# A change to a kernel

A Trainium2 kernel in raw Bass. Each change is traced through the code before it is run; then its result is given, and at the end why.

## The inputs

From the reference program:

~~~python
D_MODEL = 1024
BATCH = 1
SEQ = 512
DEPTH = 1
DEC_BATCH = 8
DEC_SEQ = 8
PAST_LEN = 4096
PAGE_SIZE = 128
N_META = 16
D_LRU = 1024
LRU_BLOCKS = 16
LRU_BW = D_LRU // LRU_BLOCKS
LRU_CONV = 4
LRU_C = 8.0
ML_HEADS = 4
D_ML = 1024
ML_DH = D_ML // ML_HEADS
MLSTM_CHUNK = 64
D_FF = 2816
FFN_CONV = 3
N_IN = D_LRU + 4 * D_ML + 2 * ML_HEADS + 2 * D_MODEL
EPS = 1e-6
kernel_name = "hawk_mlstm_parallel_gated_convffn_step"
~~~

The reference program's inputs, by name, type and shape:

~~~text
x_prompt: float32 [1, 512, 1024]
x_sample: float32 [8, 8, 1024]
state_lru_conv: float32 [1, 8, 3, 1024]
state_lru_h: float32 [1, 8, 1024]
state_mlstm_C: float32 [1, 8, 4, 256, 256]
state_mlstm_n: float32 [1, 8, 4, 256]
state_mlstm_m: float32 [1, 8, 4]
state_ffn_conv: float32 [1, 8, 2, 5632]
meta_tokens: float32 [16, 1024]
norm1_g: float32 [1, 1024]
w_in: float32 [1, 1024, 7176]
b_in: float32 [1, 7176]
lru_conv_w: float32 [1, 4, 1024]
lru_conv_b: float32 [1, 1024]
lru_w_r: float32 [1, 16, 64, 64]
lru_b_r: float32 [1, 1024]
lru_w_i: float32 [1, 16, 64, 64]
lru_b_i: float32 [1, 1024]
lru_lambda: float32 [1, 1024]
mlstm_head_g: float32 [1, 1024]
w_branch_a: float32 [1, 1024, 1024]
w_branch_b: float32 [1, 1024, 1024]
w_out: float32 [1, 1024, 1024]
norm2_g: float32 [1, 1024]
w_up: float32 [1, 1024, 5632]
ffn_conv_w: float32 [1, 3, 5632]
ffn_conv_b: float32 [1, 5632]
w_down: float32 [1, 2816, 1024]
final_g: float32 [1024]
~~~

## The kernel

This version passes the check below. Parts that the changes do not touch are left out, as marked.

~~~python
import numpy as np
import concourse.bass as bass
from concourse import mybir
from contextlib import ExitStack
F32 = mybir.dt.float32
F32R = mybir.dt.float32r
ALU = mybir.AluOpType
ACT = mybir.ActivationFunctionType
AX = mybir.AxisListType
ds = bass.ds
D = 1024
P = 128
KT = D // P
SEQ, META = 512, 16
TP = SEQ + META
NB, LS = 8, 8
T = TP + NB * LS
M0 = META - 2
HALF = M0 + 2 * P
BEGIN = 512 - HALF
HALF_D = T // 2
TD = T - META
TT = -(-T // P)
# ... lines 24 to 27 left out
LW, FW = 4, 3
FF = 2816
UPT = 2 * FF // P
HK = FF // P // 2
# ... lines 32 to 40 left out
COL_GA = COL_F + HEADS
COL_GB = COL_GA + D
C_N1, C_N2, C_BIN, C_BGA, C_BGB, C_CW, C_CB, C_BR, C_BI = 0, 8, 16, 56, 64, 72, 104, 112, 120
C_LAM, C_HG, C_H0 = 128, 136, 144
C_NS, C_FCB, C_FG = 256, 320, 364
# ... lines 46 to 48 left out
NROW = 15
COL_GROUPS = ((0, 8), (8, NROW))
ROWS = [128, 80, 116, 88, 44, 96, 96] + [88] * 8
B_GATE, B_U, B_GA, B_HEAD0, B_WA = 0, 1, 9, 17, 25
# ... lines 53 to 57 left out
B_HALF = 2 * HK + 8
B_END = B_FFN + 2 * B_HALF
# ... lines 60 to 67 stand in the diff
GATE_W = 32 + HEADS
def job(n):
    f, part = n % 8, n // 8
    return (f, 0, SPLIT) if part == 0 else (f, SPLIT, T)
PARTS = (1, 2, 0, 3)
TILES, T_NEXT = {}, T_HEAD0
for h_ in range(-1, HEADS):
    names = [("proj", h_ + 1, n_) for n_ in range(8)]
    for name_ in names:
        TILES[name_] = T_NEXT
        T_NEXT += 1
# ... lines 79 to 88 stand in the diff
UGR = LW - 1 + LS
UW = US + UGR * NB
UN = UW - (LW - 1)
UH = UN // 2
# ... lines 93 to 98 stand in the diff
TW = TT * P
PAIR = 2 * LS
# ... lines 101 to 113 left out
TB = 4 * T
SLOT = 4 * HK * P
WS = P + 16
# ... lines 117 to 122 left out
CV_N = SEQ + UG * NB
# ... lines 124 to 139 left out
        self.eng, self.sem, self.base, self.n = eng, sem, 0, 0
# ... lines 141 to 144 left out
    def wait(self):
        self.eng.wait_ge(self.sem, self.base + self.n)
# ... lines 147 to 166 left out
def hybrid_layer(nc, a, o):
    w_in, b_in = a["w_in"][0], a["b_in"][0]
    ctx = ExitStack()
    with ctx:
        base = 16512
        def sb(name, shape, off, dt=F32):
            return nc.alloc_sbuf_tensor_at(name, shape, dt, offset=base + off)
        def sem(name):
            return ctx.enter_context(nc.semaphore(name))
        o_a = 6 * SLOT
        o_c = o_a + 16 * TB + LINE
        o_b = o_c + 8 * TB
        o_h = o_b + 8 * TB
        o_p = o_h + 85568
        stage = sb("stage", [P, 2, HK * P], 0)
        whi = sb("whi", [P, 2, HK * P], 2 * SLOT, F32R)
        wlo = sb("wlo", [P, 2, HK * P], 4 * SLOT, F32R)
        def shifted(name, off):
            return sb(name, [P, 8 * T + 2], off, F32R)[:, 2:].rearrange("p (k t) -> p k t", t=T)
        def early(x, kk, t1):
            return bass.AP(x.tensor, x.offset + T * kk - 2, [x.ap[0], [1, t1 + 2]])
# ... lines 188 to 190 left out
        xh, xl = x_split[:, 0:8], x_split[:, 8:16]
        merged = sb("merged", [P, 8, T], o_c)
        hb = sb("hb", [P, 8, T], o_b)
        gs = sb("gate_scratch", [HEADS, 6, T], o_b)
        sq_tok = [sb(f"sq_tok{j}", [P, D], o_b + 4 * D * j) for j in range(2)]
# ... lines 196 to 204 stand in the diff
        def head_slot(name, shape, off):
            return [sb(f"{name}{s}", shape, o_h + SB * s + off) for s in range(2)]
# ... lines 207 to 265 left out
        pr = sb("product", [P, TD], o_c + 3 * TB + 8 * D)
        whi3 = sb("whi_third", [P, HK * P], o_p - 2 * SLOT - 64, F32R)
# ... lines 268 to 275 stand in the diff
        def gate_rows_of(ap, j):
            return bass.AP(ap.tensor, ap.offset + 32 * j, [ap.ap[0], [HEADS, 2], [1, HEADS]])
        def spaced(w):
            return w[:, 0:KT * WS].rearrange("p (k m) -> p k m", m=WS)[:, :, 0:P]
        def packed(ap):
            return ap.rearrange("p (k m) -> p k m", m=P)
# ... lines 282 to 289 left out
        cols = sb("cols", [P, NROW * P], o_p)
        r = o_p + 512 * NROW
        ident = sb("ident", [P, P], r)
        ones = sb("ones", [P, P], r + 512)
# ... lines 294 to 304 left out
        lam = [misc[:, 40 + 8 * n:48 + 8 * n] for n in range(6)]
# ... lines 306 to 319 left out
        ring = ctx.enter_context(nc.psum_tensor("ring", [P, 2, 2, 512], F32))
        bank = ctx.enter_context(nc.psum_tensor("bank", [P, 4, 512], F32))
        wide = [ring[:, s].rearrange("p h t -> p (h t)") for s in range(2)]
# ... lines 323 to 330 left out
        def bank2(s):
            return bank[:, 2 * s:2 * s + 2].rearrange("p h t -> p (h t)")
        def of(z, t0=0, t1=T):
            return z[:, BEGIN + t0:BEGIN + t1]
        def of_down(z, t0, t1=T):
# ... lines 336 to 341 stand in the diff
            return (m0, HALF), (HALF, T)
        def ffn_out(n):
# ... lines 344 to 349 left out
        w_loaded = [sem("w_loaded0"), sem("w_loaded1")]
        w_hi, w_lo = sem("w_hi"), sem("w_lo")
        tile_done, tile_evicted = sem("tile_done"), sem("tile_evicted")
        x_in = [sem(f"x_in{i}") for i in range(TT)]
# ... lines 354 to 362 stand in the diff
        lam_abs, lam_exp, gate_abs, gate_exp, gates_ready = (
            sem("lam_abs"), sem("lam_exp"), sem("gate_abs"), sem("gate_exp"), sem("gates_ready"))
# ... lines 365 to 404 left out
        act_step, dve_step, pool_step = sem("act_step"), sem("dve_step"), sem("pool_step")
# ... lines 406 to 411 left out
        def _(sp):
            def kview(w, kt_):
                return w.rearrange("(k p) m -> p k m", p=P)
            def load(b, slot, src, c0, k0=0, kn=KT):
                sp.dma_start(stage[:, slot, 0:kn * P].rearrange("p (k m) -> p k m", m=P),
                             src.rearrange("(k p) m -> p k m", p=P)[:, k0:k0 + kn, c0]
                             ).then_inc(w_loaded[slot], 16)
            def stream(b0, src, c0):
                def pair(i):
                    for j in range(2):
                        b = b0 + 2 * i + j
                        sp.wait_ge(w_lo, b - 1)
# ... lines 424 to 427 left out
            def load_tile(dst, sems, i):
                if i == 0:
                    sp.dma_start(dst[0:META, 0], meta).then_inc(sems[0], 16)
                    sp.dma_start(dst[META:P, 0], xp[0:P - META]).then_inc(sems[0], 16)
                elif i < TT - 1:
                    sp.dma_start(dst[:, i], xp[P * i - META:P * i - META + P]).then_inc(sems[i], 16)
# ... lines 434 to 444 stand in the diff
            load(2, 0, w_in, slice(P, 2 * P))
            sp.wait_ge(bd_zero, 1)
            for hf in range(2):
                lo_, hi_ = slice(BW * hf, BW * hf + BW), slice(BW - BW * hf, 2 * BW - BW * hf)
                wr, wi = (a[n][0].rearrange("(p two) c d -> two c p d", two=2)[hf] for n in ("lru_w_r", "lru_w_i"))
# ... lines 450 to 455 stand in the diff
                    (2, 64, aview(a["ffn_conv_b"][0])), (2, 108, aview(a["final_g"])),
                    (3, 0, a["ffn_conv_w"][0, 0:2].rearrange("j (f c) -> (j f) c", c=P)),
                    (4, 0, aview(a["ffn_conv_w"][0, 2])),
                    (5, 0, a["state_lru_conv"][0, 0:4].rearrange("b j (f c) -> (b j f) c", c=P)),
# ... lines 460 to 473 stand in the diff
                return D * (1 + part) + DH * h + P * j
            def main_load(g):
                b = B_U + g
                sp.wait_ge(w_lo, b - 1)
                if g < 16:
                    c0 = P * g if g < 8 else COL_GA + P * (g - 8)
                    load(b, b % 2, w_in, slice(c0, c0 + P))
                elif g < 24:
                    c0 = head_col(g - 16)
                    load(b, b % 2, w_in, slice(c0, c0 + P))
                else:
# ... lines 485 to 490 stand in the diff
                sp.dma_start(us[p % 2][BW:P, :], uc[0:BW, p]).then_inc(us_in[p % 2], 16)
# ... lines 492 to 521 left out
            def head_load(n):
                b = B_HEAD + n
                if n < 8 * HEADS:
                    c0 = head_col(n)
                else:
                    c0 = COL_GB + P * (n - 8 * HEADS)
# ... lines 528 to 688 left out
        def _(pool):
# ... lines 690 to 705 left out
            st.wait()
            for b in range(NB):
                c0 = 2 * PAIR * (b // 2) + PAIR + LS * (b % 2)
# ... lines 709 to 713 left out
            st.wait()
            for j in range(1, 4):
                st(pool.memset(mask[2 * PAIR * j:2 * PAIR * j + PAIR, 1, :], NEG))
            st.wait()
            def lo(b, slot, n):
                pool.wait_ge(w_hi, b)
                pool.tensor_tensor(spaced(wlo[:, slot]), packed(stage[:, slot, 0:n]), spaced(whi[:, slot]).bitcast(F32),
                                   ALU.subtract).then_inc(w_lo, 1)
            def los(b0, n, size):
# ... lines 723 to 750 stand in the diff
            st(pool.memset(vt[1][:, :, DH:VW], 1.0))
            st(pool.memset(q[0][:, :, 0:M0], 0.0))
            st.wait()
# ... lines 754 to 756 left out
            pool.wait_ge(w_lo, B_WB + 2)
            los(B_WB + 2, B_FFN - B_WB - 2, D)
            for i in range(2 * B_HALF):
                b = B_FFN + i
                w_, l_ = ffn_weight(i)
                pool.wait_ge(w_hi, b)
                if i % B_HALF < 2 * HK:
                    pool.tensor_tensor(spaced(l_), packed(stage[:, b % 2, 0:D]), spaced(w_).bitcast(F32), ALU.subtract
                                       ).then_inc(w_lo, 1)
                else:
                    pool.tensor_tensor(l_, stage[:, b % 2, :], w_.bitcast(F32), ALU.subtract).then_inc(w_lo, 1)
        @block.scalar
        def _(act):
            st = Chain(act, act_step)
            def hi(b, slot, n, t, loaded):
                act.wait_ge(w_loaded[slot], loaded)
                if t is not None:
                    act.wait_ge(tile_done, t)
                act.activation(spaced(whi[:, slot]), packed(stage[:, slot, 0:n]), ACT.Copy).then_inc(w_hi, 1)
            def loads_of(b):
                return 16 * ((b + 1) // 2)
# ... lines 778 to 791 left out
            for r0, src in ((72, a["lru_conv_w"][0].rearrange("j (f c) -> (j f) c", c=P)),
                            (104, aview(a["lru_conv_b"][0])), (112, aview(a["lru_b_r"][0])),
                            (120, aview(a["lru_b_i"][0]))):
                act.dma_start(rows[r0:r0 + src.shape[0], 0], src).then_inc(rows_in[0], 16)
            def square_tile(i):
                n = P if i < TT - 1 else LAST
                act.wait_ge(x_in[i], 32 if i in (0, TT - 1) else 16)
                if i:
                    st.wait()
                st(act.activation(sq_tok[0][0:n, :], x_tok[0:n, i], ACT.Square, accum_out=ss[0:n, i:i + 1]))
                st.wait()
            def rms_of(i):
                n = P if i < TT - 1 else LAST
                if i % 2:
                    act.wait_ge(x_sq, i // 2 + 1)
                act.activation(rms[0:n, i:i + 1], ss[0:n, i:i + 1], ACT.Sqrt, scale=1.0 / D,
                               bias=eps[0:n]).then_inc(rms_done, 1)
# ... lines 809 to 832 stand in the diff
            act.activation(cols[:, C_N1:C_N1 + 8], ring_bank(3)[:, 0:8], ACT.Copy).then_inc(tile_evicted, 1)
# ... lines 834 to 870 stand in the diff
                return ap.rearrange("p (h t) -> p h t", h=2)
            def lru_sigmoids(p):
                if p:
# ... lines 874 to 882 left out
                st.wait()
                st(act.activation(th[p % 2][:, :], rg[:, :], ACT.Tanh, scale=negc[:, p:p + 1]))
            def lru_decay(p):
                act.activation(u[:, p, 0:UN], rg[:, :], ACT.Exp, scale=negc[:, p:p + 1]).then_inc(lru_exp, 1)
            def lru_root(p):
                act.wait_ge(lru_q, p + 1)
                act.activation(th[p % 2][:, :], th[p % 2][:, :], ACT.Sqrt, scale=-1.0).then_inc(lru_sq, 1)
# ... lines 890 to 895 left out
            def lru_period(g):
                for p in range(8):
                    if LRU_EXP[p] == g:
                        lru_decay(p)
                if g == LRU_EXP[7]:
                    act.wait_ge(gate_abs, 1)
                    act.activation(gs[:, 2, :], gs[:, 2, :], ACT.Exp, scale=-1.0).then_inc(gate_exp, 1)
                for p in range(8):
                    if LRU_ROOT[p] == g:
                        lru_root(p)
                for p in range(8):
                    if LRU_TURN[p] == g:
                        lru_sigmoids(p)
                for p in range(8):
                    if LRU_SPLIT[p] == g:
# ... lines 911 to 917 stand in the diff
                act.wait_ge(tile_evicted, t)
                act.activation(u[:, g, US:UW].rearrange("p (b l) -> p b l", l=UGR)[:, :, LW - 1:],
                               of(z, TP).rearrange("p (b l) -> p b l", l=LS), ACT.Identity, bias=bias
# ... lines 921 to 927 left out
            def project(n):
                h, part, j = n // 8, PARTS[n % 8 // 2], n % 2
# ... lines 930 to 940 left out
                bias = cols[:, C_BIN + 8 * (part + 1) + 2 * h + j:][:, 0:1]
                if part == 1 + 1 and h >= 2:
                    act.wait_ge(c_out[6 + j], 16 * (h - 1))
                if part in (1, 2):
# ... lines 945 to 948 left out
                    act.activation(late_pairs(dst[:, j, N0:TW]), grouped(of(z, N0), PAIR),
                                   ACT.Identity, bias=bias).then_inc(tile_evicted, 1)
# ... lines 951 to 954 left out
            def spread(h):
# ... lines 956 to 958 left out
                for c in range(TT):
                    wc = wt[s][:, P * c:P * c + P]
                    act.activation(wc, wc, ACT.Exp, bias=gT[:, 4 * c + h:4 * c + h + 1]).then_inc(w_done, 1)
                act.wait_ge(eg_in[s], 16 * (h // 2 + 1))
                act.activation(ebcs[s][:, :], ebcs[s][:, :], ACT.Exp).then_inc(e_done, 1)
            def gate_evict():
                act.wait_ge(gate_rows_in, 48)
                act.wait_ge(gate_summed, 1)
# ... lines 967 to 976 stand in the diff
                if g < 8:
                    evict_u(g)
                elif g < 16:
                    f = g - 8
                    if f == 0:
                        act.wait_ge(x_spill, 16)
# ... lines 983 to 985 left out
                elif g == 24:
                    act.wait_ge(lc_done, 1)
                    st(act.activation(conv_out[:, :], bank2(0)[0:27, :], ACT.Copy))
                    act.activation(h_out[:, :], bank2(1)[0:72, 0:P], ACT.Copy).then_inc(lc_ready, 1)
            act.wait_ge(gt_done, 1)
            act.activation(guard, bank[:, 3, 0:4 * TT], ACT.Exp, scale=-1.0).then_inc(guard_ready, 1)
# ... lines 992 to 1139 left out
        def _(dve):
            st = Chain(dve, dve_step)
            stt, ts, tt, cpy = dve.scalar_tensor_tensor, dve.tensor_scalar, dve.tensor_tensor, dve.tensor_copy
            def mul_add(out, in0, scalar, in1, op0=ALU.mult, op1=ALU.add):
                return stt(out=out, in0=in0, scalar=scalar, in1=in1, op0=op0, op1=op1)
            def square_tile(i, count):
                n = P if i < TT - 1 else LAST
                dve.wait_ge(x_in[i], 16 if i < TT - 1 else 32)
                dve.wait_ge(const_done, 2)
                if count:
                    dve.wait_ge(x_sq, count)
                stt(out=sq_tok[1][0:n, :], in0=x_tok[0:n, i], scalar=1.0, in1=x_tok[0:n, i], op0=ALU.mult,
                    op1=ALU.mult, accum_out=ss[0:n, i:i + 1]).then_inc(x_sq, 1)
            def rms_diag(i, roots):
                n = P if i < TT - 1 else LAST
# ... lines 1155 to 1204 stand in the diff
                st.link(dve.reciprocal(z2, z))
                st.link(tt(z, y, z2, ALU.mult))
# ... lines 1207 to 1215 left out
            dve.wait_ge(tile_evicted, T_COLS2 + 1)
            st(ts(qb, cols[:, C_BIN + 8:C_BIN + 16], 1.0 / 16, None, ALU.mult))
            for g in range(2):
                hist = cols[:, C_LC[g]:C_LC[g] + 96].rearrange("p (b l f) -> p f b l", l=LW - 1, f=8)
                for b in range(4):
                    q0 = US + UGR * (4 * g + b)
                    st(cpy(u[:, :, q0:q0 + LW - 1], hist[:, :, b, :]))
# ... lines 1223 to 1231 stand in the diff
                st.link(ts(lam[4], L_, -1.0, 0.0, ALU.mult, ALU.max))
                st.link(tt(lam[4], lam[4], lam[1], ALU.add))
# ... lines 1234 to 1240 stand in the diff
                st(cpy(ulast[:, f, :].rearrange("p (n l) -> p n l", l=LW - 1),
                       u[:, f, US - UGR:UW].rearrange("p (n l) -> p n l", l=UGR)[:, :, LS:]))
# ... lines 1243 to 1245 left out
                mul_add(uc[:, f], u[:, f, LW - 1:UW], w[LW - 1], uc[:, f]).then_inc(conv_done, 1)
# ... lines 1247 to 1317 left out
            def gates_inter():
                A, M = yy, s4
# ... lines 1320 to 1677 left out
        def _(pe):
            def begin(t):
                if not isinstance(t, int) or t >= 2:
                    pe.wait_ge(tile_evicted, t - 1)
            def split_product(z, slot, kn, xh_, xl_, wait_k=None, ks=None, weight=None, m0=0):
                wh, wl = weight or (whi[:, slot], wlo[:, slot])
                for kk in ks or range(kn):
                    if wait_k:
                        wait_k(kk)
                    for m, (w, x) in enumerate(((wh, xh_), (wh, xl_), (wl, xh_))):
                        for t0, t1 in halves(m0):
                            x_ = x[:, kk, t0:t1] if t0 else early(x, kk, t1)
# ... lines 1690 to 1701 stand in the diff
            pe.transpose(ring_bank(3)[:, 0:8], rows[0:8, 0, :], ident[0:8, 0:8]).then_inc(tile_done, 1)
            def keep_clock(count):
# ... lines 1704 to 1712 stand in the diff
                f, t0, t1 = job(n)
                for i in tiles:
                    m = P if i < TT - 1 else LAST
                    pe.wait_ge(x_in[i], 32 if i in (0, TT - 1) else 16)
# ... lines 1717 to 1733 stand in the diff
                        last = pe.matmul(bank[32 * j:32 * j + 32, 2 + hf, 0:T // 2], gate_w[:, kk, :],
                                         x_raw[:, kk, T // 2 * hf:T // 2 * hf + T // 2], start=kk < 4, stop=kk >= 4,
                                         tile_position=(0, 32 * j), skip_group_check=True)
                last.then_inc(gate_psum, 1)
            def gate_sums():
                pe.wait_ge(gate_sel_ready, 1)
                pe.wait_ge(gate_scaled, 1)
                for hf in range(2):
# ... lines 1742 to 1750 stand in the diff
                    pe.wait_ge(tile_evicted, T_COLS + 1)
                turn(n, [0])
            for n in range(4):
                turn(n, [1]).then_inc(tile_done, 1)
            def rms_rows(part):
# ... lines 1756 to 1768 stand in the diff
                turn(n, tiles).then_inc(tile_done, 1)
            def late_turn(n):
# ... lines 1771 to 1800 stand in the diff
                if p:
# ... lines 1802 to 1808 stand in the diff
                        for hf in range(2):
                            last = pe.matmul(bank[:, 2 * g + hf, 0:UH], bd[g][:, p, :], uc[:, p, UH * hf:UH * hf + UH],
# ... lines 1811 to 1814 left out
                A, B = slice(0, BW), slice(BW, P)
                for hf in range(2):
                    c_ = slice(UH * hf, UH * hf + UH)
                    for g, k_, m_ in ((0, A, A), (0, B, B), (1, A, B), (1, B, A)):
                        x_ = us[p % 2][k_, c_] if g else uc[k_, p, c_]
# ... lines 1820 to 1832 stand in the diff
                    pe.wait_ge(w_lo, b + 1)
# ... lines 1834 to 1837 left out
                m0 = 0 if h < HEADS and PARTS[n // 2] in (1, 2) else M0
                last = split_product(wide[proj_slot(h, n)], b % 2, KT, xh, xl, ks=ks, m0=m0)
                if ks[-1] == KT - 1:
                    last.then_inc(tile_done, 1)
# ... lines 1842 to 2101 left out
~~~

## The check

Each version is built for the chip and then run in the instruction-level simulator with its race detector on. The run must end, and the outputs must be finite and agree with the reference within bounds. A version can fail by a data race, a semaphore race, a deadlock, NaN or inf, wrong values, a read of memory that it has not written, or a refusal by the build. The simulator fills memory that was never written with NaN and refuses most reads of bytes that still belong to an earlier tile.

## Change 1, to the kernel above

~~~diff
--- before.py
+++ after.py
@@ -60,8 +60,10 @@
 T_COLS = 0
 T_XN = 1
 XN = 16
-T_COLS2 = T_XN + XN
-T_U = T_COLS2 + 2
+RAW = 3
+T_RAW = T_XN + XN
+T_COLS2 = T_RAW + 2
+T_U = T_COLS2
 T_GA = T_U + 8
 T_HEAD0 = T_GA + 8
 SPLIT = 2 * P
@@ -79,10 +81,10 @@
     if h_ < 0:
         T_WA = T_NEXT
         T_NEXT += 8
-LRU_TURN = (3, 6, 9, 11, 13, 15, 17, 19)
-LRU_EXP = (4, 7, 10, 12, 14, 16, 18, 20)
-LRU_ROOT = (5, 8, 12, 14, 16, 18, 21, 21)
-LRU_SPLIT = (6, 9, 13, 15, 17, 19, 22, 23)
+LRU_TURN = (5, 7, 9, 11, 13, 15, 17, 19)
+LRU_EXP = (6, 8, 10, 12, 14, 16, 18, 20)
+LRU_ROOT = (8, 10, 12, 14, 16, 18, 21, 21)
+LRU_SPLIT = (9, 11, 13, 15, 17, 19, 22, 23)
 LRU_SWAP = (0, 6, 7, 9, 12, 14, 16, 18)
 U0 = LW - 1
 US = U0 + TP
@@ -93,6 +95,8 @@
 def proj_slot(h, n):
     return TILES["proj", h, n] % 2 if h else (T_HEAD0 + n) % 2
 def main_tile(g):
+    if g < 2:
+        return T_RAW + g
     if g < 16:
         return T_U + g
     return TILES["proj", 0, g - 16] if g < 24 else T_WA + g - 24
@@ -196,9 +200,9 @@
         resid = sb("resid", [P, 8, T], o_b)
         x_raw = sb("x_raw", [P, 8, T], o_c)
         diag = [sb(f"rms_diag{i}", [P, P], o_b + 8 * D + 512 * i) for i in range(TT)]
-        xn_full = [sb(f"xn_full{i}", [P, T - SPLIT], o_b + 8 * D + 512 * TT + 4 * (T - SPLIT) * i) for i in range(6)]
-        assert 8 * D + 512 * TT + 24 * (T - SPLIT) <= 8 * TB
+        assert 8 * D + 512 * TT <= 8 * TB
         x_tok = sb("x_tok", [P, TT, D], o_h)
+        xn = sb("xn", [P, 8, T], o_h)
         rrow = sb("rms_row", [P, T], o_h + 4 * D * TT)
         SB = 6 * TB + 10272 + 384
         assert 4 * D * TT + TB <= SB
@@ -268,8 +272,8 @@
         wlo3 = sb("wlo_third", [P, HK * P], o_p - SLOT - 64, F32R)
         assert r + 72 * UPT <= o_p - 2 * SLOT - 64
         gate_in_w = stage[:, 0, D + 296:D + 296 + 8 * KT].rearrange("p (k c) -> p k c", c=8)
-        gate_w = sb("gate_w", [P, KT, 32], o_p - 2 * SLOT - 64)
-        gate_sel = sb("gate_sel", [P, GATE_W], o_p - SLOT - 64)
+        gate_w = sb("gate_w", [P, KT, 32], o_b + 8 * D + 512 * TT)
+        gate_sel = sb("gate_sel", [P, GATE_W], o_b + 8 * D + 512 * TT + 128 * KT)
         gate_z = sb("gate_z", [P, T], o_b + 7 * TB)
         def by_halves(ap):
             return ap.rearrange("p (h t) -> p h t", h=2)
@@ -336,6 +340,10 @@
             return z[:, 512 - HALF_D + t0:512 - HALF_D + t1]
         def of_first(z, t0=0, t1=T):
             return z[:, SPLIT + t0:SPLIT + t1]
+        def z_raw(g):
+            return bank2(g)[:, SPLIT - BEGIN:] if g < 2 else wide[(T_U + g) % 2]
+        def spread_bank(part):
+            return ring[:, (T_U + 3) % 2, part]
         def ring_bank(n):
             return ring[:, n % 4 // 2, n % 2]
         def halves(m0):
@@ -354,9 +362,11 @@
         rows_in = [sem("rows_in0"), sem("rows_in1")]
         gate_rows_in, x2_in = sem("gate_in"), sem("x2_in")
         const_done, xn_hi = sem("const_done"), sem("xn_hi")
-        n1_in, gate_w_in, raw_done, diag_done, rb_psum, rb_ready, xn_lo, xn_lo_b, x_spill = (
-            sem("n1_in"), sem("gate_w_in"), sem("raw_done"), sem("diag_done"), sem("rb_psum"), sem("rb_ready"),
+        n1_in, gate_w_in, diag_done, rb_psum, rb_ready, xn_lo, xn_lo_b, x_spill = (
+            sem("n1_in"), sem("gate_w_in"), sem("diag_done"), sem("rb_psum"), sem("rb_ready"),
             sem("xn_lo"), sem("xn_lo_b"), sem("x_spill"))
+        xr_hi, xr_lo, xr_scaled, xn_scaled, x_used, u_ready = (
+            sem("xr_hi"), sem("xr_lo"), sem("xr_scaled"), sem("xn_scaled"), sem("x_used"), sem("u_ready"))
         rms_done, x_sq = sem("rms_done"), sem("x_sq")
         gate_sel_ready, gate_psum, gate_scaled, gate_summed, gate_evicted = (
             sem("gate_sel_ready"), sem("gate_psum"), sem("gate_scaled"), sem("gate_summed"), sem("gate_evicted"))
@@ -434,11 +444,13 @@
                 else:
                     sp.dma_start(dst[0:TAIL, i], xp[SEQ - TAIL:SEQ]).then_inc(sems[i], 16)
                     sp.dma_start(dst[TAIL:LAST, i], xs).then_inc(sems[i], 16)
-            for i in range(TT):
+            for i in range(2):
+                load_tile(x_tok, x_in, i)
+            load(1, 1, w_in, slice(0, P))
+            for i in range(2, TT):
                 load_tile(x_tok, x_in, i)
             sp.dma_start(gate_in_w, w_in.rearrange("(k p) m -> p k m", p=P)[:, :, COL_I:COL_I + 2 * HEADS]
                          ).then_inc(gate_w_in, 16)
-            load(1, 1, w_in, slice(0, P))
             def params(arrived, group):
                 for rtile, r0, src in group:
                     sp.dma_start(rows[r0:r0 + src.shape[0], rtile], src).then_inc(arrived, 16)
@@ -450,6 +462,8 @@
                 sp.dma_start(bd[0][lo_, :, lo_], wr).then_inc(bd_in, 16)
                 sp.dma_start(bd[1][lo_, 0:1, lo_], wi[:, 0:1]).then_inc(bd_in, 16)
                 sp.dma_start(bd[1][hi_, 1:8, lo_], wi[:, 1:8]).then_inc(bd_in, 16)
+            sp.wait_ge(w_lo, 1)
+            load(3, 1, w_in, slice(2 * P, 3 * P))
             params(rows_in[1], ((1, 0, aview(a["lru_lambda"][0])), (1, 8, aview(a["mlstm_head_g"][0])),
                     (1, 16, a["state_lru_h"][0].rearrange("b (f c) -> (b f) c", c=P)),
                     (2, 0, a["state_mlstm_n"][0].rearrange("b h (i c) -> (b h i) c", c=P)),
@@ -460,14 +474,12 @@
                     (6, 0, a["state_lru_conv"][0, 4:8].rearrange("b j (f c) -> (b j f) c", c=P))))
             sp.dma_start(rows[0:2 * UPT, 7:7 + NB],
                          a["state_ffn_conv"][0].rearrange("b j (f c) -> (j f) b c", c=P)).then_inc(rows_in[1], 16)
-            sp.wait_ge(w_lo, 2)
-            load(3, 1, w_in, slice(2 * P, 3 * P))
             sp.wait_ge(const_done, 2)
             sp.dma_start(gbias[:, 0:1], b_in[COL_I:COL_F].rearrange("(h o) -> h o", o=1)).then_inc(gate_rows_in, 16)
             sp.dma_start(gbias[:, 1:2], b_in[COL_F:COL_GA].rearrange("(h o) -> h o", o=1)).then_inc(gate_rows_in, 16)
             with nc.allow_non_contiguous_dma(reason="32 single values"):
                 sp.dma_start(mst, a["state_mlstm_m"][0].rearrange("b h -> h b")).then_inc(gate_rows_in, 16)
-            sp.wait_ge(raw_done, XN)
+            sp.wait_ge(tile_evicted, T_XN + XN)
             sp.dma_start(xdram, flat(x_raw[:, :, :])).then_inc(x_spill, 16)
             def head_col(n):
                 h, part, j = n // 8, PARTS[n % 8 // 2], n % 2
@@ -485,6 +497,8 @@
                     load(b, b % 2, a["w_branch_a"][0], slice(P * (g - 24), P * (g - 24) + P))
             def swap_halves(p):
                 sp.wait_ge(conv_done, p + 1)
+                if p <= 1:
+                    sp.wait_ge(xn_lo, 2)
                 if p >= 3:
                     sp.wait_ge(lru_ps, p - 1)
                 sp.dma_start(us[p % 2][0:BW, :], uc[BW:P, p]).then_inc(us_in[p % 2], 16)
@@ -723,28 +737,30 @@
                 with pool.Fori(0, n // 2) as i:
                     for j in range(2):
                         lo(b0 + 2 * i + j, (b0 + j) % 2, size)
-            def xn_low(n):
-                f, t0, t1 = job(n)
-                pool.wait_ge(xn_hi, n + 1)
-                pool.tensor_tensor(xl[:, f, t0:t1], xn_full[n % 6][:, 0:t1 - t0], xh[:, f, t0:t1].bitcast(F32),
-                                   ALU.subtract).then_inc(xn_lo, 1)
-            xn_low(0)
-            xn_low(1)
+            lo(1, 1, D)
             pool.wait_ge(gate_w_in, 16)
             pool.wait_ge(tile_evicted, T_COLS + 1)
             pool.tensor_tensor(gate_w[:, :, 0:2 * HEADS], gate_in_w,
                                cols[:, C_N1:C_N1 + KT].rearrange("p (k o) -> p k o", o=1).to_broadcast([P, KT, 2 * HEADS]),
                                ALU.mult).then_inc(w_lo, 1)
-            for n in range(2, 8):
-                xn_low(n)
             sel_ = gate_sel[:, :]
             sel = bass.AP(sel_.tensor, sel_.offset, [sel_.ap[0], [32, 2], [1, HEADS]])
             st.link(pool.tensor_tensor(sel, gate_rows_of(ident[:, :], 0), gate_rows_of(ident[:, :], 1), ALU.add))
             st.link(pool.tensor_tensor(sel, sel, gate_rows_of(ident[:, :], 2), ALU.add))
             pool.tensor_tensor(sel, sel, gate_rows_of(ident[:, :], 3), ALU.add).then_inc(gate_sel_ready, 1)
-            pool.wait_ge(w_lo, 2)
             lo(2, 0, D)
-            los(3, B_WA + 5, D)
+            pool.wait_ge(w_hi, 3)
+            pool.tensor_tensor(spaced(wlo3), packed(stage[:, 1, 0:D]), spaced(whi3).bitcast(F32), ALU.subtract
+                               ).then_inc(w_lo, 1)
+            pool.wait_ge(tile_evicted, T_XN + XN)
+            pool.wait_ge(rb_ready, 2)
+            for f in range(5, 8):
+                pool.tensor_tensor(xn[:, f], x_raw[:, f], rrow[:, :], ALU.mult).then_inc(xr_scaled, 1)
+            lo(4, 0, D)
+            for f in range(2):
+                pool.wait_ge(xn_hi, f + 1)
+                pool.tensor_tensor(xl[:, f], xn[:, f], xh[:, f].bitcast(F32), ALU.subtract).then_inc(xn_lo, 1)
+            los(5, B_WA + 3, D)
             pool.wait_ge(lru_h, 8)
             pool.wait_ge(lru_ps, 8)
             st(pool.memset(vt[0][:, :, DH:VW], 1.0))
@@ -809,24 +825,45 @@
             def raw_copy(n):
                 f, t0, t1 = job(n)
                 act.wait_ge(tile_done, T_XN + n + 1)
-                act.activation(x_raw[:, f, t0:t1], ring_bank(n)[:, 0:t1 - t0], ACT.Copy).then_inc(raw_done, 1)
+                act.wait_ge(tile_evicted, T_XN + n)
+                act.activation(x_raw[:, f, t0:t1], ring_bank(n)[:, 0:t1 - t0], ACT.Copy).then_inc(tile_evicted, 1)
             def row_copy(part):
                 t0, t1 = (0, SPLIT) if part == 0 else (SPLIT, T)
                 act.wait_ge(rb_psum, part + 1)
-                act.activation(rrow[:, t0:t1], bank[:, 3 - part, 0:t1 - t0], ACT.Copy).then_inc(rb_ready, 1)
-            def xn_high(n):
+                act.activation(rrow[:, t0:t1], spread_bank(part)[:, 0:t1 - t0], ACT.Copy).then_inc(rb_ready, 1)
+            def raw_high(n):
                 f, t0, t1 = job(n)
                 act.wait_ge(tile_evicted, T_XN + n + 1)
-                act.activation(xh[:, f, t0:t1], xn_full[n % 6][:, 0:t1 - t0], ACT.Copy).then_inc(xn_hi, 1)
-            def columns(t, m0, m1):
+                act.activation(xh[:, f, t0:t1], x_raw[:, f, t0:t1], ACT.Copy, scale=cols[:, C_N1 + f:C_N1 + f + 1]
+                               ).then_inc(xr_hi, 1)
+            def xn_high(f):
+                if f < 6:
+                    act.wait_ge(x_used, f + 2)
+                else:
+                    act.wait_ge(tile_done, T_U + 3)
+                if f < 5:
+                    act.wait_ge(xn_scaled, f + 1)
+                    act.activation(xh[:, f], xn[:, f], ACT.Copy).then_inc(xn_hi, 1)
+                else:
+                    act.wait_ge(xr_scaled, f - 4)
+                    act.activation(xh[:, f], xn[:, f], ACT.Copy, scale=cols[:, C_N1 + f:C_N1 + f + 1]).then_inc(xn_hi, 1)
+            def columns(n, z):
+                t, (m0, m1) = T_COLS2 + n, COL_GROUPS[n]
+                act.wait_ge(tile_evicted, t)
                 act.wait_ge(tile_done, t + 1)
                 for m in range(m0, m1):
-                    ins = act.activation(cols[:, P * m:P * m + ROWS[m]],
-                                         wide[t % 2][:, P * (m - m0):P * (m - m0) + ROWS[m]], ACT.Copy)
+                    ins = act.activation(cols[:, P * m:P * m + ROWS[m]], z[:, P * (m - m0):P * (m - m0) + ROWS[m]], ACT.Copy)
                     if m < m1 - 1:
                         st(ins)
                     else:
                         ins.then_inc(tile_evicted, 1)
+            def add_bias(g):
+                bias = cols[:, C_BIN + g:C_BIN + g + 1]
+                act.wait_ge(tile_evicted, (T_RAW if g < 2 else T_U) + g + 1)
+                prompt = u[:, g, U0:US]
+                sample = u[:, g, US:UW].rearrange("p (b l) -> p b l", l=UGR)[:, :, LW - 1:]
+                st(act.activation(prompt, prompt, ACT.Identity, bias=bias))
+                act.activation(sample, sample, ACT.Identity, bias=bias).then_inc(u_ready, 1)
             square_tile(0)
             rms_of(0)
             act.wait_ge(tile_done, T_COLS + 1)
@@ -834,37 +871,27 @@
             for n in range(4):
                 raw_copy(n)
             rms_of(1)
+            hi(1, 1, D, None, 16)
+            for n in range(8):
+                raw_high(n)
+            square_tile(2)
+            for n in range(8, 12):
+                raw_copy(n)
+            raw_high(8)
+            raw_high(9)
+            hi(2, 0, D, None, loads_of(2))
+            for n in range(10, XN):
+                raw_high(n)
+            act.wait_ge(w_loaded[1], loads_of(3))
+            act.activation(spaced(whi3), packed(stage[:, 1, 0:D]), ACT.Copy).then_inc(w_hi, 1)
+            square_tile(4)
+            for i in range(2, TT):
+                rms_of(i)
             row_copy(0)
-            square_tile(2)
-            rms_of(2)
-            for n in range(2):
-                xn_high(n)
-                raw_copy(n + 4)
-            square_tile(4)
-            rms_of(4)
-            rms_of(3)
-            for n in (2, 3):
-                xn_high(n)
-                raw_copy(n + 4)
-            hi(1, 1, D, None, 16)
             row_copy(1)
-            xn_high(4)
-            xn_high(5)
-            raw_copy(8)
-            raw_copy(9)
-            xn_high(6)
-            xn_high(7)
-            raw_copy(10)
-            raw_copy(11)
-            for n in range(8, 12):
-                xn_high(n)
-                raw_copy(n + 4)
-            for n in range(12, XN):
-                xn_high(n)
-            hi(2, 0, D, None, loads_of(2))
-            for n in range(2):
-                act.wait_ge(tile_evicted, T_COLS2 + n)
-                columns(T_COLS2 + n, *COL_GROUPS[n])
+            hi(4, 0, D, T_RAW + 2, loads_of(4))
+            columns(0, wide[(T_U + 3) % 2])
+            columns(1, bank2(0))
             act.wait_ge(lam_abs, 1)
             act.activation(lam[0], lam[0], ACT.Exp, scale=-1.0).then_inc(lam_exp, 1)
             def hu(ap):
@@ -911,7 +938,7 @@
                         lru_split(p)
             def evict_u(g):
                 t = T_U + g
-                z = bank2(0)[:, SPLIT - BEGIN:] if g == 0 else wide[t % 2]
+                z = wide[t % 2]
                 bias = cols[:, C_BIN + g:C_BIN + g + 1]
                 act.wait_ge(tile_done, t + 1)
                 st(act.activation(u[:, g, U0:US], of(z, 0, TP), ACT.Identity, bias=bias))
@@ -967,10 +994,16 @@
                 st(act.activation(by_halves(gs[:, 0, :]), bank[0:HEADS, 2:4, 0:T // 2], ACT.Identity, bias=gbias[:, 0:1]))
                 act.activation(by_halves(gs[:, 1, :]), bank[32:32 + HEADS, 2:4, 0:T // 2], ACT.Copy
                                ).then_inc(gate_evicted, 1)
-            for g in range(31):
-                if g:
-                    lru_period(g)
-                if g == 2:
+            for f in range(4):
+                xn_high(f)
+            hi(5, 1, D, T_RAW + 1, loads_of(5))
+            for f in range(4, 8):
+                xn_high(f)
+            for g in range(RAW):
+                add_bias(g)
+            for g in range(RAW, 31):
+                lru_period(g)
+                if g == 4:
                     gate_evict()
                 main_hi(g)
                 t = main_tile(g)
@@ -1155,50 +1188,65 @@
                 dve.wait_ge(rms_done, roots)
                 st.link(dve.reciprocal(rms[0:n, i:i + 1], rms[0:n, i:i + 1]))
                 ts(diag[i][0:n, 0:n], ident[0:n, 0:n], rms[0:n, i:i + 1], None, ALU.mult).then_inc(diag_done, 1)
-            def xn_scaled(n):
+            def raw_copy(n):
                 f, t0, t1 = job(n)
-                dve.wait_ge(rb_ready, n // 8 + 1)
-                dve.wait_ge(raw_done, n + 1)
-                if 6 <= n < 14:
-                    dve.wait_ge(xn_lo, n - 5)
-                elif n >= 14:
-                    dve.wait_ge(xn_lo_b, n - 13)
-                mul_add(xn_full[n % 6][:, 0:t1 - t0], ring_bank(n)[:, 0:t1 - t0], cols[:, C_N1 + f:C_N1 + f + 1],
-                        rrow[:, t0:t1], ALU.mult, ALU.mult).then_inc(tile_evicted, 1)
-            def xn_low(n):
+                dve.wait_ge(tile_done, T_XN + n + 1)
+                dve.wait_ge(tile_evicted, T_XN + n)
+                cpy(x_raw[:, f, t0:t1], ring_bank(n)[:, 0:t1 - t0]).then_inc(tile_evicted, 1)
+            def raw_low(n):
                 f, t0, t1 = job(n)
-                dve.wait_ge(xn_hi, n + 1)
-                tt(xl[:, f, t0:t1], xn_full[n % 6][:, 0:t1 - t0], xh[:, f, t0:t1].bitcast(F32), ALU.subtract
-                   ).then_inc(xn_lo_b, 1)
+                dve.wait_ge(xr_hi, n + 1)
+                mul_add(xl[:, f, t0:t1], x_raw[:, f, t0:t1], cols[:, C_N1 + f:C_N1 + f + 1], xh[:, f, t0:t1].bitcast(F32),
+                        ALU.mult, ALU.subtract).then_inc(xr_lo, 1)
+            def u_scaled(g):
+                t = (T_RAW if g < 2 else T_U) + g
+                z = z_raw(g)
+                dve.wait_ge(tile_done, t + 1)
+                dve.wait_ge(tile_evicted, t)
+                st(tt(u[:, g, U0:US], of(z, 0, TP), rrow[:, 0:TP], ALU.mult))
+                st.wait()
+                tt(u[:, g, US:UW].rearrange("p (b l) -> p b l", l=UGR)[:, :, LW - 1:],
+                   of(z, TP).rearrange("p (b l) -> p b l", l=LS), rrow[:, TP:T].rearrange("p (b l) -> p b l", l=LS),
+                   ALU.mult).then_inc(tile_evicted, 1)
+            def xn_low(f):
+                dve.wait_ge(xn_hi, f + 1)
+                if f < 5:
+                    tt(xl[:, f], xn[:, f], xh[:, f].bitcast(F32), ALU.subtract).then_inc(xn_lo_b, 1)
+                else:
+                    mul_add(xl[:, f], xn[:, f], cols[:, C_N1 + f:C_N1 + f + 1], xh[:, f].bitcast(F32),
+                            ALU.mult, ALU.subtract).then_inc(xn_lo_b, 1)
             st.link(dve.memset(bd[0][:, :, :], 0.0))
             dve.memset(bd[1][:, :, :], 0.0).then_inc(bd_zero, 1)
             dve.wait_ge(const_done, 2)
             rms_diag(0, 1)
             square_tile(1, 0)
+            for n in range(4, 8):
+                raw_copy(n)
             rms_diag(1, 2)
-            dve.wait_ge(tile_evicted, T_XN)
-            for n in range(4):
-                xn_scaled(n)
+            for n in range(8):
+                raw_low(n)
             square_tile(3, 1)
-            rms_diag(2, 3)
-            rms_diag(3, 5)
-            rms_diag(4, 5)
-            for n in range(4, 8):
-                xn_scaled(n)
-            dve.wait_ge(w_hi, 1)
-            dve.wait_ge(w_lo, 1)
-            tt(spaced(wlo[:, 1]), packed(stage[:, 1, 0:D]), spaced(whi[:, 1]).bitcast(F32), ALU.subtract).then_inc(w_lo, 1)
-            xn_scaled(8)
-            xn_scaled(9)
-            xn_low(8)
-            xn_scaled(10)
-            xn_low(9)
-            xn_scaled(11)
-            for n in range(10, 14):
-                xn_low(n)
-                xn_scaled(n + 2)
-            for n in (14, 15):
-                xn_low(n)
+            for n in range(12, XN):
+                raw_copy(n)
+                if n > 13:
+                    raw_low(n - 6)
+            for n in range(10, XN):
+                raw_low(n)
+            for i in range(2, TT):
+                rms_diag(i, i + 1)
+            dve.wait_ge(rb_ready, 2)
+            u_scaled(0)
+            u_scaled(1)
+            for f in range(5):
+                mul_add(xn[:, f], x_raw[:, f], cols[:, C_N1 + f:C_N1 + f + 1], rrow[:, :], ALU.mult, ALU.mult
+                        ).then_inc(xn_scaled, 1)
+            u_scaled(2)
+            xn_low(2)
+            xn_low(3)
+            dve.wait_ge(gate_psum, 1)
+            tt(by_halves(gate_z[:, :]), bank[:, 2:4, 0:T // 2], by_halves(rrow[:, :]), ALU.mult).then_inc(gate_scaled, 1)
+            for f in range(4, 8):
+                xn_low(f)
             st(dve.memset(u[:, :, 0:LW - 1], 0.0))
             def log1p_first(y, z, z2, p):
                 st.link(ts(z, y, 2.0, None, ALU.add))
@@ -1223,9 +1271,6 @@
             def lru_rates():
                 L_ = cols[:, C_LAM:C_LAM + 8]
                 mul_add(lam[0], L_, -1.0, L_, ALU.mult, ALU.max).then_inc(lam_abs, 1)
-                dve.wait_ge(gate_psum, 1)
-                dve.wait_ge(rb_ready, 2)
-                tt(by_halves(gate_z[:, :]), bank[:, 2:4, 0:T // 2], by_halves(rrow[:, :]), ALU.mult).then_inc(gate_scaled, 1)
                 dve.wait_ge(lam_exp, 1)
                 log1p_first(*lam[0:4])
                 log1p_rest(*lam[0:4])
@@ -1234,7 +1279,10 @@
                 ts(negc, lam[4], -LRU_C, None, ALU.mult).then_inc(negc_ready, 1)
                 st(cpy(nst[:, 1:NS, :], cols[:, C_NS:C_NS + 64].rearrange("p (b n) -> p b n", n=8)))
             def conv(f):
-                dve.wait_ge(tile_evicted, T_U + 1 + f)
+                if f < RAW:
+                    dve.wait_ge(u_ready, f + 1)
+                else:
+                    dve.wait_ge(tile_evicted, T_U + 1 + f)
                 if f == 0:
                     st.wait()
                 w = [cols[:, C_CW + 8 * m + f:C_CW + 8 * m + f + 1] for m in range(LW)]
@@ -1690,12 +1738,9 @@
                             last = pe.matmul(of(z, t0 or -2, t1), w[:, kk * WS:kk * WS + P], x_,
                                              start=kk == 0 and m == 0, stop=kk == kn - 1 and m == 2)
                 return last
-            def gemm(b, t, bslot, tslot, kn, xh_, xl_, wait_k=None, m0=M0, free=None):
+            def gemm(b, t, bslot, tslot, kn, xh_, xl_, wait_k=None, m0=M0):
                 pe.wait_ge(w_lo, b + 1)
-                if free is None:
-                    begin(t)
-                else:
-                    pe.wait_ge(tile_evicted, free)
+                begin(t)
                 split_product(wide[tslot], bslot, kn, xh_, xl_, wait_k, m0=m0).then_inc(tile_done, 1)
             pe.wait_ge(const_done, 2)
             pe.wait_ge(n1_in, 16)
@@ -1704,9 +1749,9 @@
                 for _ in range(count):
                     pe.transpose(bank[:, 0, 0:P], ident[:, :], ident[:, :])
             keep_clock(10)
-            def row_transposes(t, m0, m1):
+            def row_transposes(z, m0, m1):
                 for m in range(m0, m1):
-                    last = pe.transpose(wide[t % 2][:, P * (m - m0):P * (m - m0) + ROWS[m]],
+                    last = pe.transpose(z[:, P * (m - m0):P * (m - m0) + ROWS[m]],
                                         rows[0:ROWS[m], m, :], ident[0:ROWS[m], 0:ROWS[m]])
                 last.then_inc(tile_done, 1)
             def turn(n, tiles):
@@ -1717,17 +1762,18 @@
                     last = pe.transpose(ring_bank(n)[:, P * i - t0:P * i - t0 + m], x_tok[0:m, i, P * f:P * f + P],
                                         ident[0:m, 0:m])
                 return last
-            def part_step(z, M, step, wh, wl, kk, part):
-                f, t0, t1 = job(8 * part + kk)
-                pe.wait_ge(xn_lo_b if part else xn_lo, kk + 1)
-                for m, (w, x) in enumerate(((wh, xh), (wh, xl), (wl, xh))):
-                    last = pe.matmul(of_first(z, t0, t1)[0:M], w[:, step * kk:step * kk + M], x[:, f, t0:t1],
+            def raw_step(g, part, kk):
+                n = 8 * part + kk
+                f, t0, t1 = job(n)
+                slot = (B_U + g) % 2
+                pe.wait_ge(w_lo, 3 if g else 1)
+                pe.wait_ge(xr_lo, n + 1)
+                for m, (w, x) in enumerate(((whi, xh), (whi, xl), (wlo, xh))):
+                    last = pe.matmul(of_first(bank2(g), t0, t1), w[:, slot, WS * kk:WS * kk + P], x[:, f, t0:t1],
                                      start=kk == 0 and m == 0, stop=kk == KT - 1 and m == 2)
                 return last
             def gate_products():
-                pe.wait_ge(w_lo, 1)
-                pe.wait_ge(raw_done, XN)
-                pe.wait_ge(rb_ready, 2)
+                pe.wait_ge(tile_evicted, T_RAW + 2)
                 for hf in range(2):
                     for kk in range(KT):
                         j = kk % 4
@@ -1742,9 +1788,6 @@
                     last = pe.matmul(bank[0:GATE_W, 2 + hf, 0:T // 2], gate_sel[:, :],
                                      gate_z[:, T // 2 * hf:T // 2 * hf + T // 2], start=True, stop=True)
                 last.then_inc(gate_summed, 1)
-            def first_step(part, kk):
-                pe.wait_ge(w_lo, 2)
-                return part_step(bank2(0), P, WS, whi[:, 1], wlo[:, 1], kk, part)
             for n in range(4):
                 if n == 3:
                     keep_clock(4)
@@ -1756,13 +1799,10 @@
                 tiles = range(2) if part == 0 else range(2, TT)
                 for i in tiles:
                     m = P if i < TT - 1 else LAST
-                    if i == 1:
-                        keep_clock(5)
                     pe.wait_ge(diag_done, i + 1)
-                    last = pe.matmul(bank[:, 3 - part, P * (i - tiles[0]):P * (i - tiles[0]) + m], ones[0:m, :],
+                    last = pe.matmul(spread_bank(part)[:, P * (i - tiles[0]):P * (i - tiles[0]) + m], ones[0:m, :],
                                      diag[i][0:m, 0:m], start=i == tiles[0], stop=True, skip_group_check=True)
                 last.then_inc(rb_psum, 1)
-            rms_rows(0)
             keep_clock(6)
             def next_turn(n, tiles):
                 pe.wait_ge(tile_evicted, T_XN + n - 3)
@@ -1771,30 +1811,41 @@
                 next_turn(n, range(2, TT))
             for n in range(4, 8):
                 next_turn(n, range(2))
-            keep_clock(10)
-            rms_rows(1)
+            keep_clock(12)
+            for kk in range(4):
+                raw_step(0, 0, kk)
             for n in range(8, 12):
                 late_turn(n)
-            first_step(0, 0)
-            first_step(0, 1)
-            late_turn(12)
-            first_step(0, 2)
-            first_step(0, 3)
-            late_turn(13)
-            first_step(0, 4)
-            first_step(0, 5)
-            late_turn(14)
-            first_step(0, 6)
-            first_step(0, 7)
-            late_turn(15)
-            for kk in range(7):
-                first_step(1, kk)
-            pe.wait_ge(rows_in[0], 16 * 7)
-            pe.wait_ge(rows_in[1], 16 * 11)
-            pe.wait_ge(tile_evicted, T_COLS2)
-            for n in range(2):
-                row_transposes(T_COLS2 + n, *COL_GROUPS[n])
-            first_step(1, 7).then_inc(tile_done, 1)
+            for kk in range(4, 8):
+                raw_step(0, 0, kk)
+            for n in range(12, 16):
+                late_turn(n)
+            for kk in range(4):
+                raw_step(0, 1, kk)
+            for kk in range(4):
+                raw_step(1, 0, 2 * kk)
+                raw_step(1, 0, 2 * kk + 1)
+                last = raw_step(0, 1, 4 + kk)
+            last.then_inc(tile_done, 1)
+            for kk in range(8):
+                last = raw_step(1, 1, kk)
+            last.then_inc(tile_done, 1)
+            pe.wait_ge(w_lo, 4)
+            pe.wait_ge(tile_evicted, T_XN + XN)
+            for kk in range(KT):
+                last = split_product(wide[(T_U + 2) % 2], None, KT, xh, xl, ks=[kk], weight=(whi3[:, :], wlo3[:, :]), m0=0)
+                last.then_inc(x_used if kk < KT - 1 else tile_done, 1)
+                if kk == 0:
+                    rms_rows(0)
+                    rms_rows(1)
+                elif kk == 4:
+                    pe.wait_ge(rows_in[0], 16 * 7)
+                    pe.wait_ge(rows_in[1], 16 * 11)
+                    pe.wait_ge(rb_ready, 2)
+                    row_transposes(wide[(T_U + 3) % 2], *COL_GROUPS[0])
+                elif kk == 6:
+                    pe.wait_ge(tile_evicted, T_RAW + 1)
+                    row_transposes(bank2(0), *COL_GROUPS[1])
             gate_products()
             def lru_gates(p):
                 pe.wait_ge(conv_done, p + 1)
@@ -1802,7 +1853,7 @@
                     pe.wait_ge(lru_sig, p)
                 else:
                     pe.wait_ge(bd_in, 96)
-                    pe.wait_ge(tile_evicted, T_U + 1)
+                    pe.wait_ge(tile_evicted, T_COLS2 + 2)
                     pe.wait_ge(gate_evicted, 1)
                 if p == 0:
                     for g in range(2):
@@ -1820,13 +1871,18 @@
                         last = pe.matmul(bank[m_, 2 * g + hf, 0:UH], bd[g][k_, p, m_], x_, start=True, stop=True,
                                          tile_position=(k_.start, m_.start), skip_group_check=True)
                 last.then_inc(lru_ps, 1)
-            for g in range(1, 16):
+            def xn_split(kk):
+                if kk < 2:
+                    pe.wait_ge(xn_lo, kk + 1)
+                else:
+                    pe.wait_ge(xn_lo_b, kk - 1)
+            for g in range(RAW, 16):
                 if g in LRU_TURN:
                     lru_gates(LRU_TURN.index(g))
-                elif g == 2:
+                elif g == 4:
                     gate_sums()
-                gemm(B_U + g, T_U + g, (B_U + g) % 2, (T_U + g) % 2, KT, xh, xl, m0=0 if g < 8 else M0,
-                     free=T_COLS2 + 2 if g == 1 else None)
+                gemm(B_U + g, T_U + g, (B_U + g) % 2, (T_U + g) % 2, KT, xh, xl, xn_split if g == RAW else None,
+                     m0=0 if g < 8 else M0)
             def fill(h, n, ks=range(KT)):
                 b, t = (B_HEAD if h else B_HEAD0) + 8 * h + n, TILES["proj", h, n]
                 if ks[0] == 0:
~~~

### Trace

1. Hunks in order.
 - Constants: RAW=3, T_RAW=17, T_COLS2=T_U=19; the LRU tables move; `main_tile` maps g<2 to tiles 17 and 18.
 - Layout: `xn_full` goes; `xn` lies over `x_tok` at o_h; `gate_w` and `gate_sel` move into o_b.
 - Views: `z_raw` and `spread_bank`. Semaphores: `xr_hi`, `xr_lo`, `xr_scaled`, `xn_scaled`, `x_used`, `u_ready`; `raw_done` goes.
 - SP: weight loads 1 and 3 come earlier, the spill waits on `tile_evicted`, `us` gets a wait on `xn_lo`.
 - Pool: `lo(1)`, the gate weights, `lo(2)`, the third weight slot, xn 5..7, xl 0..1.
 - ACT: `raw_high`, new `xn_high`, `columns`, `add_bias`; the order is rewritten, and `xn_high` now stands just before the g loop.
 - DVE: `raw_copy`, `raw_low`, `u_scaled`, `xn_low`; the gate scaling leaves `lru_rates`; `conv` waits on `u_ready`.
 - PE: raw steps for g=0,1, the g=2 product from `whi3`/`wlo3`, transposes inside it, a main loop from g=3.

2. Tile numbers. With T_U = T_COLS2, do two tiles share a number? PE increments `tile_done` to 1 (first columns), to 17 (16 turns), 18 and 19 (raw g=0 and 1), 20 at kk=4, 21 at kk=6, and 22 at kk=7 of g=2. g=2 has t=T_U+2=21, so its wait is 22. g=3 has t=22. The two column tiles take 19 and 20, the numbers that g=0 and 1 would have had, but those use 17 and 18. No clash.

3. `tile_evicted` comes from two engines. `raw_copy` waits for T_XN+n before its increment: ACT n=0..3, DVE 4..7, ACT 8..11, DVE 12..15, ending at 17. `u_scaled(0)` waits 17 and gives 18, `u_scaled(1)` gives 19, `columns` give 20 and 21, `u_scaled(2)` waits 21 and gives 22. `add_bias(2)` waits 22 before ACT evicts g=3. The chain is total, so no wait can be met by another increment.

4. Weight counts. Pool gives `w_lo` 1 (b=1), 2 (gate_w), 3 (b=2), 4 (third slot, b=3), 5 (b=4). PE waits 1, 3, 4 and, in `gemm`, b+1=5. ACT gives `w_hi` 1, 2, 3, 4, 5 for the same blocks. Load 3 waits for `w_lo` 1, after both readers of stage slot 1. `los(5, B_WA + 3)` covers 5..32, as 3..32 did; 28 is even.

5. PSUM. `of_first` puts part 0 in columns 256..511 and part 1 in 512..847 of `bank2(g)`; `z_raw` shifts by 256-242=14, so `of` reads those columns. g=2 accumulates in wide[1]. `spread_bank` is ring slot 0, free after PE waits for `tile_evicted` 17. `row_transposes` waits `rb_ready` 2 before rewriting slot 0, and `tile_evicted` 18 before banks 0 and 1. By the Trainium skill's PSUM page a first matmul clears bits only in its own bank and quadrants, so the open g=2 group keeps its sum. `keep_clock` writes bank 0, but its last call precedes `raw_step(0, 0, 0)`.

6. Overwriting xh during g=2. `early(x, kk, t1)` also reads the last two columns of row kk-1. Does `xn_high(f)` wait long enough? It waits `x_used` f+2, meaning that kk=f+1 has finished; f=5 waits 7, the count after kk=6; f=6 and 7 wait `tile_done` 22. Both readers of row f are covered.

7. First half, for a cycle. PE's first raw steps need `w_lo` 1 and `xr_lo` 1..4. ACT reaches `hi(1)` after its first four copies and `rms_of(1)`, whose `x_sq` 1 comes from DVE's `square_tile(1)`. DVE's copies 4..7 need turns 4..7, which PE issues earlier. Late turns 12..15 need evictions 10..13, the last of them from ACT's copy 11, issued after `raw_high(7)`, which needs only DVE's copies 4..7. DVE's `raw_low(8)` needs `xr_hi` 9, given after ACT's copies. No cycle.

8. Middle. DVE's wait for `rb_ready` 2 needs both `row_copy` calls, which need `rms_rows` after kk=0, which needs `w_lo` 4 and `diag_done` 5; DVE makes the diagonals before waiting. ACT `columns(0, ...)` needs `tile_evicted` 19 from `u_scaled(1)` and `tile_done` 20; PE reaches kk=4 without any `xn_high`. `columns(1, ...)` needs `tile_done` 21, also reached. PE then finishes kk=7. DVE runs the five products into `xn`, and `u_scaled(2)` passes with 22 and 21.

9. Next on DVE is `xn_low(2)`, whose first line is `dve.wait_ge(xn_hi, f + 1)`, so `xn_hi` >= 3. The only increments of `xn_hi` printed are those of ACT's `xn_high`. Where is ACT? After `columns(1, bank2(0))` the unchanged body-level lines are `act.wait_ge(lam_abs, 1)` and the Exp of `lam[0]`. The calls `for f in range(4): xn_high(f)` stand much later, after the definition of `gate_evict`. So ACT needs `lam_abs` before it makes any `xn_hi`.

10. Who gives `lam_abs`? `mul_add(lam[0], L_, -1.0, L_, ALU.mult, ALU.max).then_inc(lam_abs, 1)`, inside DVE's `def lru_rates():`. That definition stands after the body-level calls `xn_low(2)`, `xn_low(3)`, the `gate_psum` wait and `xn_low(4..7)`, so any call to it is issued after them. The call line is left out, but it cannot come before the definition. Could another engine give it? The diff shows ACT only waiting for it, and `lam[0]` is produced in that instruction.

11. Is a way round open? Each engine's instruction stream is executed in order, and a sequencer does not pass an unmet wait to a later instruction of its own. DVE holds at `xn_hi` 3 with 0 reached; ACT holds at `lam_abs` 1 with 0 reached. In the old order ACT issued all sixteen `xn_high` before `columns` and the `lam_abs` wait, so the edge ran one way only. Moving `xn_high` past that wait closed the cycle. Pool also stops, at `xn_hi` 1 for xl row 0, and PE stops at `gemm` g=3 for `xn_lo` 1.

12. Remaining places. `xn` (18944 bytes) ends before `rrow` at o_h+20480, and x_tok's readers are finished before `rb_ready` 2. `gate_w` ends at o_b+11776 and `gate_sel` at +11920, below `gate_z` at +16576; `gs` crosses them only after `gate_summed`. `conv` and Pool's xl rows 0 and 1 could meet if `uc` shares bytes with `xn`; the layout of `uc` is left out, and that code comes after the stop anyway.

13. Ranking: the ACT/DVE cycle over `lam_abs` and `xn_hi` is certain on every schedule and comes before any `conv`. The unseen overlap of `uc` or `u` is only possible. The forecast is a deadlock, with ACT at `lam_abs` and DVE at `xn_hi`.

Verdict before the run: it deadlocks (chance of passing: 3 in 100).

### Result

The version failed with a data race.

~~~text
RaceCondition: Single-core race (core 0)
WRITE(cols_134) without proper synchronization with prior op READ(cols_134) which is DVE instruction #43, but this WRITE is only synchronized with DVE instructions through #42.
Prior Instruction I-2502 : DVE TensorScalarPtr out=[dt.float32@xn_66_set:[[4736, 128], [1, 592]]] in=[dt.float32@x_raw_59_set:[[4736, 128], [1, 592]], dt.float32@cols_134_set:[[1920, 128], [1, 1]], dt.float32@rms_row_67_set:[[592, 128], [1, 592]]] op0=AluOpType.mult reverse0=False op1=AluOpType.mult reverse1=False apply_transpose=False is_tensor_scalar_addr=False is_scalar_tensor_tensor=True is_tensor_tensor_scan=False negate_second_output=False  update:S[xn_scaled]++1
Current Instruction I-1211 : ACT Activation wait:S[tile_done]>=20 out=[dt.float32@cols_134_set:[[1920, 128], [1, 128]]] in=[dt.float32@ring_set:[[2048, 128], [1, 128]], 0, 1, 0] func=ActivationFunctionType.Copy  update:S[act_step]++1
~~~

## Trying a fix

DVE instruction #43 (I-2502) is the first product into `xn`, reading the norm gain at `cols` column 0. ACT's I-1211, waiting for `tile_done` 20, is `columns(0, ...)` with m=0: it rewrites columns 0 to 127. Its `tile_evicted` wait of 19 reaches only `u_scaled(1)`, DVE #42. The change placed five gain readers after that increment. Columns 0 to 7 already hold these values from the first transpose, so `columns` must start at `C_N2`; this also clears the later gain readers without another wait. A second ordering fault is hidden behind the race: steps 9 to 11 hold. ACT waits `lam_abs` before its first `xn_high`, while DVE needs `xn_hi` 3 before `lru_rates`. The `lam_abs` wait and its Exp must follow all eight `xn_high` calls.

~~~diff
--- before.py
+++ after.py
@@ -853,5 +853,7 @@
                 act.wait_ge(tile_done, t + 1)
                 for m in range(m0, m1):
-                    ins = act.activation(cols[:, P * m:P * m + ROWS[m]], z[:, P * (m - m0):P * (m - m0) + ROWS[m]], ACT.Copy)
+                    c0 = 0 if m else C_N2
+                    ins = act.activation(cols[:, P * m + c0:P * m + ROWS[m]],
+                                         z[:, P * (m - m0) + c0:P * (m - m0) + ROWS[m]], ACT.Copy)
                     if m < m1 - 1:
                         st(ins)
@@ -893,6 +895,4 @@
             columns(0, wide[(T_U + 3) % 2])
             columns(1, bank2(0))
-            act.wait_ge(lam_abs, 1)
-            act.activation(lam[0], lam[0], ACT.Exp, scale=-1.0).then_inc(lam_exp, 1)
             def hu(ap):
                 return ap.rearrange("p (h t) -> p h t", h=2)
@@ -1000,4 +1000,6 @@
             for f in range(4, 8):
                 xn_high(f)
+            act.wait_ge(lam_abs, 1)
+            act.activation(lam[0], lam[0], ACT.Exp, scale=-1.0).then_inc(lam_exp, 1)
             for g in range(RAW):
                 add_bias(g)
~~~

The gain columns are no longer rewritten, so the reported pair no longer overlaps. DVE can finish `xn_low(7)` and reach `lru_rates`; ACT then supplies `lam_exp` before `add_bias`, and no count changes. The old order already required `lru_rates` before any eviction-dependent `conv`, so this place is likely free of a cycle. The remaining risk is the left-out layout of `uc`, `us` and `u`, and waits in left-out code that the first race may have hidden. Chance of passing: 66 in 100.

The patched version failed with a data race.

~~~text
RaceCondition: Single-core race (core 0)
READ(x_split_52) without proper synchronization with prior op WRITE(x_split_52) which is Activation instruction #72, but this READ is only synchronized with Activation instructions through #64.
Prior Instruction I-1254 : ACT Activation wait:S[xr_scaled]>=3 out=[dt.float32r@x_split_52_set+4146:[[9474, 128], [1, 592]]] in=[dt.float32@xn_66_set+4144:[[4736, 128], [1, 592]], 0, dt.float32@cols_134_set+7:[[1920, 128], [1, 1]], 0] func=ActivationFunctionType.Copy  update:S[xn_hi]++1
Current Instruction I-4857 :  PE Matmult out=[dt.float32@ring_set+240:[[2048, 128], [1, 272]]] in=[dt.float32r@x_split_52_set+4736:[[9474, 128], [1, 272]], dt.float32r@whi_50_set:[[2816, 128], [1, 128]]] start_tensor_calc=False stop_tensor_calc=False tile_size=(128, 128) tile_position=(0, 0) 
~~~

### A second try, on top of the first

The first try's two faults are gone: the run now reaches the g=3 product. A third one, which they hid, shows. `x_split` has 2 padding columns, so `xh` row 7 starts at 2+7*592=4146 and `xl` row 0 at 2+8*592=4738. For `xl` and kk=0, `early` subtracts 2, so I-4857 reads from 4736: the last two columns of `xh` row 7, written by ACT instruction #72 (I-1254), `xn_high(7)`. The change's `xn_split(0)` waits only `xn_lo` 1, which does not cover that row; PE's known ACT prefix ends at #64. PE must wait `xn_hi` 8 at kk=0. Later steps reach back only to rows that `xn_lo` and `xn_lo_b` cover, and in g=2 the earlier `xr_lo` 16 covers row 7.

~~~diff
--- before.py
+++ after.py
@@ -1875,4 +1875,6 @@
                 last.then_inc(lru_ps, 1)
             def xn_split(kk):
+                if kk == 0:
+                    pe.wait_ge(xn_hi, 8)
                 if kk < 2:
                     pe.wait_ge(xn_lo, kk + 1)
~~~

All eight `xn_hi` increments come from ACT, so the wait orders PE behind I-1254. It closes no cycle: `xn_high(7)` needs `tile_done` 22, Pool's third scaled row and the weight load before it, none of which needs g=3, and PE has issued `gate_products` already. No count or space changes. What remains is a further hidden fault in `conv`, the gate path or left-out layouts, which this run may not have reached. Chance of passing: 71 in 100.

The patched version passed the check.

The last two runs differ only by the wait for `xn_hi` 8, so they bear that repair out. The two repairs of the first try were run only together. The patched version was not run on a chip. "PE must wait `xn_hi` 8" is too strong: `of(z, t0 or -2, t1)` puts the stray columns before those that `evict_u` reads, so leaving them out for `xl` at kk=0 should also do. By the printed `evict_u`, the wait changes no value that is used; it meets the check's demand for order. The first try's "`columns` must start at `C_N2`" is too strong as well: a wait for `xn_scaled` 5 before the write would also order it after the five products (not run). The wait cures the race but over-orders, giving up the row-by-row overlap of g=3's first products with `xn_high`.

## Why change 1 failed

An engine's write must be synchronized with every earlier read of its bytes by another engine, as the message puts it for this ACT write and DVE read. In the passing kernel the wait before `columns` was for `tile_evicted` 17, which DVE's last `xn_scaled` raised, so all its scaling reads had finished.

On a chip the race would likely do no harm (not run): both copies carry transposes of the same `rows[0:8, 0, :]`, so the same values land.

The second race's rule is the mirror: a read needs its writer's completion, even where the product of the bytes is thrown away.

The trace in hindsight. The forecast named the wrong failure. Step 8 went past the place: it set `columns(0, ...)` and "DVE runs the five products into `xn`" side by side, and checked only for a cycle. That a wait can be met does not show that it orders the data. The operand `cols[:, C_N1 + f:C_N1 + f + 1]` beside the write `cols[:, P * m:P * m + ROWS[m]]` at m=0 shows the overlap. Step 3's chain of counts is right, but the five products raise no count in it. Step 4's "for the same blocks" is wrong for the fifth `w_hi`, which `hi(5, 1, ...)` gives for block 5, while Pool's listed blocks end at 4; the failure does not turn on it.

The cycle of steps 9 to 11 follows from the printed code, if no left-out line raises `lam_abs` or `xn_hi`. It lies later than the race, and no run reached it. The patched version lacks it: ACT's wait for `lam_abs` follows all `xn_high`.

Step 6 examined `early` only for g=2. At g=3 and kk=0 it reaches back from `xl` into `xh`, since both are slices of `x_split`. The second run showed that race.

To carry over. When a change moves reads of a buffer, or a later rewrite of it, list every earlier reader of the rewritten range, small scalar columns included, and check that the rewrite is ordered after each one, by its own wait or by a chain of others. Where a view starts before its row, count the bytes in front of it too.
